# A change to a kernel

A Trainium2 kernel in Tile for eight cores. Each change is traced through the code before it is run; then its result is given, and at the end why.

## The inputs

From the reference program:

~~~python
D_MODEL = 1024
BATCH = 1
SEQ = 256
DEPTH = 2
N_A = DEPTH // 2
N_B = DEPTH - N_A
N_DENSE = (DEPTH + 1) // 2
N_MOE = DEPTH // 2
MEM_LEN = 256
HEAD_DIM = 64
MEM_HEADS = 4
MEM_DIM = MEM_HEADS * HEAD_DIM
MIX_DIM = D_MODEL - MEM_DIM
GLA_HEADS = 4
GLA_DV = MIX_DIM // GLA_HEADS
GLA_DK = GLA_DV // 2
GLA_KDIM = GLA_HEADS * GLA_DK
GLA_GATE_RANK = 16
GLA_GATE_NORM = 16.0
GLA_CHUNK = 64
DIFF_HEADS = MIX_DIM // (2 * HEAD_DIM)
DIFF_VDIM = 2 * HEAD_DIM
Q_BLOCK = 128
ROPE_THETA = 10000.0
FFN_DENSE = 2816
N_EXPERTS = 8
TOP_K = 2
FFN_EXPERT = 3584
MOE_BLOCK = 256
EPS = 1e-6
A_SPLITS = (GLA_KDIM, 2 * GLA_KDIM, 2 * GLA_KDIM + MIX_DIM, 2 * GLA_KDIM + 2 * MIX_DIM,
            2 * GLA_KDIM + 2 * MIX_DIM + GLA_GATE_RANK)
W_IN_A = 2 * GLA_KDIM + 2 * MIX_DIM + GLA_GATE_RANK + MEM_DIM
W_IN_B = MIX_DIM + MEM_DIM
kernel_name = "yoco_gla_diffattn_moe_memory"
_drawn_inputs = setup_float32
def setup_float32(seed: int = 0) -> dict:
    key = jax.random.key(0)
    ks = list(jax.random.split(key, 32))
    it = iter(ks)
    def normal(shape, scale):
        return jax.random.normal(next(it), shape, jnp.float32) * scale
    def w(shape, fan_in):
        return normal(shape, fan_in ** -0.5)
    def gain(shape):
        return 1.0 + normal(shape, 0.02)
    return {
        "x": normal((BATCH, SEQ, D_MODEL), 1.0),
        "mem": normal((BATCH, MEM_LEN, D_MODEL), 1.0),
        "g_mix": gain((DEPTH, D_MODEL)),
        "g_ffn": gain((DEPTH, D_MODEL)),
        "w_mem_kv": w((DEPTH, D_MODEL, 2 * MEM_DIM), D_MODEL),
        "w_out": w((DEPTH, D_MODEL, D_MODEL), D_MODEL),
        "w_in_a": w((N_A, D_MODEL, W_IN_A), D_MODEL),
        "w_gk_up": w((N_A, GLA_GATE_RANK, GLA_KDIM), GLA_GATE_RANK),
        "b_gk": normal((N_A, GLA_KDIM), 0.01),
        "g_gla": gain((N_A, GLA_DV)),
        "g_kv": gain((D_MODEL,)),
        "w_kv": w((D_MODEL, 2 * MIX_DIM), D_MODEL),
        "w_in_b": w((N_B, D_MODEL, W_IN_B), D_MODEL),
        "lambda_q1": normal((N_B, HEAD_DIM), 0.1),
        "lambda_k1": normal((N_B, HEAD_DIM), 0.1),
        "lambda_q2": normal((N_B, HEAD_DIM), 0.1),
        "lambda_k2": normal((N_B, HEAD_DIM), 0.1),
        "g_subln": gain((N_B, DIFF_VDIM)),
        "w_dense_gate": w((N_DENSE, D_MODEL, FFN_DENSE), D_MODEL),
        "w_dense_up": w((N_DENSE, D_MODEL, FFN_DENSE), D_MODEL),
        "w_dense_down": w((N_DENSE, FFN_DENSE, D_MODEL), FFN_DENSE),
        "w_router": w((N_MOE, D_MODEL, N_EXPERTS), D_MODEL),
        "w_exp_gate": w((N_MOE, N_EXPERTS, D_MODEL, FFN_EXPERT), D_MODEL),
        "w_exp_up": w((N_MOE, N_EXPERTS, D_MODEL, FFN_EXPERT), D_MODEL),
        "w_exp_down": w((N_MOE, N_EXPERTS, FFN_EXPERT, D_MODEL), FFN_EXPERT),
        "g_final": gain((D_MODEL,)),
    }
def setup_float32(seed=0):
    import zlib
    import numpy as np
    out = dict(_drawn_inputs(seed))
    spreads = {}
    factors = {'b_gk': 8.0, 'g_kv': 3.203, 'g_subln': 2.723, 'g_final': 2.809}
    for name, (base, spread) in spreads.items():
        noise = np.random.default_rng([zlib.crc32(name.encode()), seed]).standard_normal(out[name].shape)
        drawn = base * np.exp(spread * noise) if base else spread * noise
        out[name] = __import__('jax').numpy.asarray(drawn.astype(out[name].dtype))
    for name, factor in factors.items():
        out[name] = (out[name] * factor).astype(out[name].dtype)
    return out
def setup_inputs():
    return {k: jnp.asarray(v).astype(jnp.bfloat16) for k, v in setup_float32(0).items()}
~~~

## The kernel

This version passes the check below. Parts that the changes do not touch are left out, as marked.

~~~python
import contextlib
import math
import numpy as np
import ml_dtypes
import concourse.bass as bass
from concourse import mybir
ALL = ("core_a", "core_b", "hbm")
BF = mybir.dt.bfloat16
F32 = mybir.dt.float32
F16 = mybir.dt.float16
I32 = mybir.dt.int32
ACT = mybir.ActivationFunctionType
OP = mybir.AluOpType
AX = mybir.AxisListType
ENG = mybir.EngineType
EPS = 1e-6
GROUPS = [list(range(8))]
LAMBDA_INIT = 0.8 - 0.6 * math.exp(-0.3)
ROWS, PASSES = 88, 3
K0, KN = (0, 6), (6, 2)
KS = range(8)
def input_shard_spec():
    return {
        "w_exp_gate": (None, ALL, None, None),
        "w_exp_up": (None, ALL, None, None),
        "w_exp_down": (None, ALL, None, None),
        "w_dense_gate": (None, None, ALL),
        "w_dense_up": (None, None, ALL),
        "w_dense_down": (None, ALL, None),
        "w_out": (None, None, ALL),
        "w_in_b": (None, None, ALL),
        "w_router": (None, ALL, None),
        "w_mem_kv": (None, None, ALL),
    }
def _constants():
    f = np.zeros((8, 128, 16), np.float32)
    t = np.zeros((8, 128, 512), np.float16)
    b = np.zeros((8, 128, 64), np.float32)
    inv = (10000.0 ** (-np.arange(32, dtype=np.float32) / 32)).astype(np.float32)
    ang = np.arange(256, dtype=np.float32)[:, None] * inv[None, :]
    cos = np.cos(ang).T
    sin = np.sin(ang).T
    for c in range(8):
        diff = c < 6
        if diff:
            t[c, :, 0:256] = np.concatenate([cos, cos, cos, cos], 0)
            t[c, :, 256:512] = np.concatenate([-sin, sin, -sin, sin], 0)
        else:
            t[c, :, 0:256] = 1.0
        f[c, :, 0] = c % 2
        f[c, :, 1] = float(diff)
        f[c, :, 2] = float(not diff)
        f[c, :, 4 + c] = 1.0
        for i in range(32):
            tk = 32 * c + i
            b[c, tk % 128, 32 * (tk // 128) + i] = 1.0
    return f, t, b.astype(ml_dtypes.bfloat16)
def kernel(tc, ins, outs):
    nc = tc.nc
    V, S, P, T, Y = nc.vector, nc.scalar, nc.gpsimd, nc.tensor, nc.sync
    pid = nc.partition_id()
    head = pid // 2
    half = pid % 2
    cf_np, ct_np, cb_np = _constants()
    ct_d = nc.inline_tensor(ct_np, name="cst_f16")
    cf_d = nc.inline_tensor(cf_np, name="cst_f32")
    cb_d = nc.inline_tensor(cb_np, name="cst_bf16")
    keep = contextlib.ExitStack()
    keep.enter_context(tc.manual_schedule(engines={ENG.SP, ENG.Activation, ENG.DVE, ENG.PE, ENG.Pool}))
    pc = keep.enter_context(tc.sbuf_pool(name="pc", bufs=1))
    pe = keep.enter_context(tc.sbuf_pool(name="pe", bufs=1))
    ps = keep.enter_context(tc.psum_pool(name="ps", bufs=8))
    early = contextlib.ExitStack()
    pw = early.enter_context(tc.sbuf_pool(name="pw", bufs=1))
    pt = early.enter_context(tc.sbuf_pool(name="pt", bufs=10))
    def psum(shape, dt=F32):
        return ps.tile(shape, dt, name="ps", tag="ps")
    def mm(out, lhsT, rhs, start=True, stop=True):
        return T.matmul(out, lhsT, rhs, start=start, stop=stop)
    tags = {}
    for t, names in {
        "A": "xpo mixA yR mixB", "B": "mem x1A x2A", "C": "junk0 memT yS",
        "E": "w_qm w_q1", "F": "w_v0 w_k1", "G": "w_g0 w_v1", "D": "w_du wr", "H": "wo0 wo1", "I": "xrT x2T",
    }.items():
        for n_ in names.split():
            tags[n_] = t
    def wt(name, shape, dt=BF):
        return pw.tile(shape, dt, name=name, tag=tags.get(name, name))
    def tmp(name, shape, dt=F32):
        return pt.tile(shape, dt, name=name, tag="t")
    queue = []
    def ld(out, in_, depth=0):
        i = Y.dma_start(out=out, in_=in_)
        if depth is None:
            return
        if depth and len(queue) >= depth:
            tc.add_manual_dep(i.ins, queue[-depth], mybir.DependencyInfo(
                mybir.DependencyClass.Sync, mybir.DependencyReason.DATA))
        queue.append(i.ins.name)
    def preload(name):
        S.preload_act_table_set(name)
    preload("natural_log_exp_and_others")
    wm = pc.tile([128, 512], BF, name="wm")
    V.memset(wm[:], 1.0)
    w_dg = wt("w_dg", [128, 8, 352])
    w_du = wt("w_du", [128, 8, 352])
    w_dd = wt("w_dd", [128, 3, 1024])
    xin = ins["x"]
    xpo = wt("xpo", [128, 2, 1024])
    cb = pc.tile([128, 64], BF, name="cb")
    ident = pc.tile([128, 128], BF, name="ident")
    id16 = pc.tile([128, 128], F16, name="id16")
    identf = wt("identf", [128, 128], F32)
    triu = wt("triu", [128, 128])
    dmask = wt("dmask", [128, 128])
    selk = wt("selk", [128, 128])
    causal = wt("causal", [128, 2, 256])
    ones = wm[:, 0:128]
    P.affine_select(ident[:], ones, [[1, 128]], OP.is_equal, 0.0, base=0, channel_multiplier=-1)
    P.tensor_copy(id16[:], ident[:])
    P.affine_select(triu[:], ones, [[1, 128]], OP.is_ge, 0.0, base=0, channel_multiplier=-1)
    P.tensor_copy(dmask[:], triu[:])
    P.memset(dmask[0:64, 64:128], 0.0)
    P.tensor_copy(identf[:], ident[:])
    P.memset(selk[:], 0.0)
    P.tensor_copy(selk[64:128, 0:64], ident[64:128, 64:128])
    P.memset(causal[:], 0.0)
    P.affine_select(causal[:], causal[:], [[128, 2], [-1, 256]], OP.is_ge, -1e30, base=0, channel_multiplier=1)
    ident, triu, dmask = ident[:], triu[:], dmask[:]
    cbv = cb_d[bass.ds(pid, 1), :, :].rearrange("o p f -> (o p) f")
    cf = wt("cf", [128, 16], F32)
    ct = wt("ct", [128, 512], F16)
    gst = wt("gst", [16, 128])
    gst2 = wt("gst2", [32, 128])
    wa = ins["w_in_a"][0].rearrange("(k p) n -> p k n", p=128)
    w_gk = wt("w_gk", [128, 8, 16])
    w_qm = wt("w_qm", [128, 8, 64])
    w_k0 = wt("w_k0", [128, 8, 96])
    wgk = wt("wgk", [16, 96])
    bgk = wt("bgk", [1, 96])
    mem = wt("mem", [128, 2, 1024])
    wml = wt("wml", [128, 2, 8, 64])
    w_q0 = wt("w_q0", [128, 8, 96])
    w_v0 = wt("w_v0", [128, 8, 256])
    vrow = wt("vrow", [1, 576])
    vall = wt("vall", [128, 576])
    ggla, gsub = vall[:, 0:192], vall[:, 448:576]
    lqk = vall[:, 192:448].rearrange("p (i f) -> p i f", i=4)
    w_g0 = wt("w_g0", [128, 8, 256])
    wo0 = wt("wo0", [128, 4, 2, 128])
    wod = ins["w_out"]
# ... lines 152 to 164 left out
    tiny += [(vrow[:, 192 + 64 * i:256 + 64 * i], ins[n][:, :])
             for i, n in enumerate(["lambda_q1", "lambda_k1", "lambda_q2", "lambda_k2"])]
    tiny += [(vrow[:, 448:576], ins["g_subln"][:, :]), (gst2[0:16, :], ins["g_ffn"].rearrange("l (k p) -> (l k) p", p=128)),
             (gst2[16:24, :], ins["g_kv"].rearrange("(k p) -> k p", p=128)),
             (gst2[24:32, :], ins["g_final"].rearrange("(k p) -> k p", p=128))]
    def ld_tiny(n):
        for _ in range(n):
            ld(*tiny.pop(0), None)
# ... lines 173 to 189 left out
    for w_, d_ in ((w_dg, ins["w_dense_gate"]), (w_du, ins["w_dense_up"])):
        dv = d_[0].rearrange("(k p) n -> p k n", p=128)
        for k in range(0, 8, 2):
            ld(w_[:, k:k + 2, :], dv[:, k:k + 2, :], 6 if w_ is w_dg and k < 6 else 4)
            if smalls:
                ld(*smalls.pop(0), None)
    def load_l1():
        ld(w_q1[:], ins["w_in_b"][0].rearrange("(p k) n -> p k n", k=8), 4)
        wkv = ins["w_kv"].rearrange("(p k) n -> p k n", k=8)
# ... lines 199 to 213 left out
    weg_t = pe.tile([128, 7, 8, 512], BF, name="weg")
    weg = [weg_t[:, i] for i in range(7)]
    weu = [pe.tile([128, 8, 512], BF, name="weu%d" % i) for i in range(4)]
    def ld_gu(t, d, i):
        for k in KS:
            ld(t[:, k, :], d[:, k, 512 * i:512 * i + 512], 7)
    eps = pc.tile([128, 1], F32, name="eps")
    V.memset(eps[:], EPS)
    onesf = wt("onesf", [128, 128], F32)
    V.memset(onesf[:], 1.0)
    def warm(n):
        w_ps = psum([128, 512])
        for _ in range(n):
            mm(w_ps[:], wm[:, 0:128], wm[:])
    warm(7)
    gT = pc.tile([128, 48], F32, name="gT")
    def gains(src, a, b):
        g_ps = psum([128, b - a], BF)
        T.transpose(g_ps[:], src[:], ident[0:b - a, 0:b - a])
        V.tensor_copy(gT[:, a:b], g_ps[:])
    gains(gst, 0, 16)
    n_rs = [0]
    def rstd_of(out, ss, n, scale=None):
        n_rs[0] += 1
        t = pc.tile(list(out.shape), F32, name="rs_tmp%d" % n_rs[0])
        S.activation(t[:], ss, ACT.Ln, bias=eps[0:out.shape[0], :], scale=1.0 / n if scale is None else scale)
        S.activation(out, t[:], ACT.Exp, scale=-0.5)
    def bcast_rows(rs, name, m=128):
        dg = tmp(name + "d", [128, 2, 128], F16)
        for b in range(2):
            V.tensor_scalar(dg[:, b, :], id16[:], rs[:, b:b + 1], None, OP.mult)
        o_ps = psum([m, 256])
        mm(o_ps[:], wm[:, 0:m], dg[:].rearrange("p b f -> p (b f)"))
        o = tmp(name, [m, 256])
        S.copy(o[:], o_ps[:])
        return o
    iota_i = pc.tile([128, 96], I32, name="iota_i")
    P.iota(iota_i[:], [[1, 96]], base=1, channel_multiplier=0)
    iota = pc.tile([128, 96], F32, name="iota")
# ... lines 253 to 257 left out
    r0 = wt("r0", [128, 2], F32)
    S.activation(junk0[:], xpo[:, 1, :], ACT.Square, accum_out=ss0[:, 1:2])
    S.activation(junk0[:], xpo[:, 0, :], ACT.Square, accum_out=ss0[:, 0:1])
    rstd_of(r0[:], ss0[:], 1024)
    tps = {}
    for b in (1, 0):
        tp = tps[b] = psum([128, 8, 128], BF)
        for k in KS:
            T.transpose(tp[:, k, :], xpo[:, b, 128 * k:128 * k + 128], ident)
    def hg(b):
        for k0 in (0, 4):
            V.tensor_tensor(hgT[:, k0:k0 + 4, 128 * b:128 * b + 128], tps[b][:, k0:k0 + 4, :],
                            gT[:, k0:k0 + 4].unsqueeze(2).broadcast_to([128, 4, 128]), OP.mult)
    hg(1)
    hg(0)
# ... lines 273 to 277 left out
    for b in range(2):
        tp = psum([128, 8, 128], BF)
        for k in KS:
            T.transpose(tp[:, k, :], mem[:, b, :].rearrange("p (c k) -> p k c", k=8)[:, k, :], ident)
        mts.append(tp)
    rb0 = bcast_rows(r0, "rb0", 16)
    for b in range(2):
        S.copy(memT[:, :, 128 * b:128 * b + 128], mts[b][:])
    gl_ps = psum([16, 256])
    for k in KS:
# ... lines 288 to 293 left out
    z_ps = psum([96, 256])
    mm(z_ps[:], wgk[:], gl[:], True, False)
    mm(z_ps[:], bgk[:], wm[0:1, 0:256], False, True)
    kv_ps = psum([128, 256])
    for k in KS:
# ... lines 299 to 301 left out
    ze = tmp("ze", [96, 256])
    S.activation(ze[:], za[:], ACT.Exp, scale=-1.0)
    zl = tmp("zl", [96, 256])
    S.activation(zl[:], ze[:], ACT.Ln, bias=1.0)
    kvb = wt("kvb", [128, 256], F16)
    S.copy(kvb[:], kv_ps[:])
    qm = wt("qm", [64, 128], F16)
    S.copy(qm[:], qm_ps[:])
    kT_ps = psum([96, 256])
    for k in KS:
        mm(kT_ps[:], w_k0[:, k, :], hgT[:, k, :], k == 0, k == 7)
    qT_ps = psum([96, 128])
    for k in KS:
        mm(qT_ps[:], w_q0[:, k, :], hgT[:, k, 128:256], k == 0, k == 7)
    def collect(n, *tiles):
        return tc.collective(replica_groups=GROUPS, shared_outs=list(tiles), sems=n)
    def exchange(cc, sems, pairs):
        incs = []
        for sem, (kind, dst, src, pat) in zip(sems, pairs):
            incs.append(cc.remote_dma_broadcast_einops(dst, src, remote_sem=sem, **{kind: pat},
                                                       **({"sizes": {"k": 8}} if pat is REMAP else {})))
        for sem, inc, (kind, dst, src, pat) in zip(sems, incs, pairs):
            cc.wait_inc(sem, inc, acquire=[dst])
    GATHER = "R p f -> S p R f"
    REMAP = "R (a k) f -> S (R a) k f"
    QS = 96 ** -0.5
# ... lines 328 to 335 left out
    kvm = wt("kvm", [128, 8, 256], F16)
    with collect(1, kvm[:]) as cc:
        exchange(cc, cc.sems, [("repeat", kvm[:], kvb[:], GATHER)])
    gk = tmp("gk", [96, 256])
    V.scalar_tensor_tensor(gk[:], z_ps[:], 0.0, zl[:], OP.min, OP.subtract)
    B = tmp("B", [96, 256])
    for b in (1, 0):
        V.tensor_tensor_scan(B[:, 128 * b:128 * b + 128], onesf[0:96, :], gk[:, 128 * b:128 * b + 128], 0.0, OP.mult, OP.add)
    I16 = 1.0 / 16.0
    Bo = B[:, 128:256]
    Bc = tmp("Bc", [96, 128])
    V.tensor_tensor(Bc[:].rearrange("p (c t) -> p c t", c=2), Bo.rearrange("p (c t) -> p c t", c=2),
                    B[:, 159:224:64].unsqueeze(2).broadcast_to([96, 2, 64]), OP.subtract)
    pb = wt("pb", [96, 1], F32)
    V.tensor_scalar(pb[:], B[:, 127:128], I16, None, OP.mult)
# ... lines 351 to 453 left out
    with collect(3, mixA[:], x1A[:], ssA1[:]) as cc:
        exchange(cc, cc.sems[:1], [("repeat", mixA[:], mixT[:].rearrange("p b f -> p (b f)"), GATHER)])
# ... lines 456 to 477 left out
        x1p = x1_ps[:].rearrange("p a t -> p (a t)")
        def sumsq_part(x_ps, name):
            sq = wt("sq_" + name, [128, 256])
            S.activation(sq[:], x_ps, ACT.Square)
            s_ps = psum([128, 2])
            for b in range(2):
                mm(s_ps[:, b:b + 1], sq[:, 128 * b:128 * b + 128], ones[:, 0:1])
            s_ = wt("ssp_" + name, [128, 2], F32)
            S.copy(s_[:], s_ps[:])
            return s_
# ... lines 488 to 492 left out
        exchange(cc, cc.sems[1:], [("repeat", x1A[:], x1g[:], GATHER), ("repeat", ssA1[:], ssp1[:], GATHER)])
# ... lines 494 to 512 left out
    warm(12)
    def rstd_gathered(ssA, name):
        s_ = wt("ssum_" + name, [128, 2], F32)
        V.tensor_reduce(s_[:], ssA[:].rearrange("p r b -> p b r"), AX.X, OP.add)
        r_ = wt("rs_" + name, [128, 2], F32)
        rstd_of(r_[:], s_[:], 1024)
        return r_
    rs1 = rstd_gathered(ssA1, "x1")
    M = (128, 128, 96)
# ... lines 522 to 545 left out
    y_ps = [psum([128, 2, 256]) for j in range(4)]
# ... lines 547 to 551 left out
    for j in range(4):
        if j % 2:
            S.copy(yS[:, 2 * j:2 * j + 2, :], y_ps[j][:])
        else:
            V.tensor_copy(yS[:, 2 * j:2 * j + 2, :], y_ps[j][:])
    wr = wt("wr", [128, 2, 8, 128], F16)
    for i, src in enumerate((w_qh, w_kh)):
        s4 = src[:].rearrange("p k (a b c) -> p (k a) b c", a=2, b=2)
        d4 = wr[:, i].rearrange("p k (a b c) -> p (k a) b c", a=2, b=2)
        for bb in range(2):
            S.copy(d4[:, :, bb, :], s4[:, :, 1 - bb, :])
    yR = wt("yR", [128, 8, 256], F16)
    x2A = wt("x2A", [128, 8, 256], F16)
    ssA2 = wt("ssA2", [128, 8, 2], F32)
    with collect(3, yR[:], x2A[:], ssA2[:]) as cc:
        exchange(cc, cc.sems[:1], [("rearrange", yR[:], yS[:], "R p S f -> S p R f")])
        wo1 = wt("wo1", [128, 8, 128])
        ld(wo1[:], wod[1].rearrange("(p k) n -> p k n", k=8), 7)
# ... lines 570 to 574 left out
        for a in range(2):
            sel_m = selk[64:128, :] if a == 0 else ident[64:128, :]
            mm(KM_ps[:], sel_m, kv1[64:128, a, :], a == 0, a == 1)
        KM = wt("KM", [128, 256], F16)
        V.tensor_scalar(KM[:], KM_ps[:], ism, None, OP.mult)
        VM_ps = psum([128, 2, 2, 64], F16)
        for b in range(2):
            for a in range(2):
                T.transpose(VM_ps[:, b, a, :], kv1[64:128, 2 + a, 128 * b:128 * b + 128],
                            id16[64:128, 64:128])
        VM = wt("VM", [128, 2, 128], F16)
        V.tensor_scalar(VM[:], VM_ps[:].rearrange("p b a f -> p b (a f)"), ism, None, OP.mult)
# ... lines 587 to 592 left out
        V.tensor_tensor(nlam[:], lam[:, 1:2], lam[:, 0:1], OP.subtract)
        V.tensor_scalar(nlam[:], nlam[:], -LAMBDA_INIT, isd, OP.add, OP.mult)
        V.tensor_scalar(nlam[:], nlam[:], ism, None, OP.add)
        x2_ps = psum([128, 256])
        mm(x2_ps[:], identf[:], x1T[:], True, False)
        warm(6)
        for r in KS:
            mm(x2_ps[:], ident, yR[:, r, :], False, r == 7)
        x2b = wt("x2b", [128, 256], F16)
        V.tensor_copy(x2b[:], x2_ps[:])
        ssp2 = sumsq_part(x2_ps[:], "x2")
        x2T = wt("x2T", [128, 256], F32)
        V.tensor_copy(x2T[:], x2_ps[:])
        exchange(cc, cc.sems[1:], [("repeat", x2A[:], x2b[:], REMAP), ("repeat", ssA2[:], ssp2[:], GATHER)])
    warm(9)
    def proj(w, add=None):
        o = psum([128, 256])
        for k in KS:
            mm(o[:], w[:, k, :], x2A[:, k, :], k == 0, k == 7 and add is None)
        if add is not None:
            mm(o[:], id16[:], add[:], False, True)
        return o
    ka = proj(w_kh, KM)
    kr = psum([128, 256])
# ... lines 617 to 619 left out
    rsd = wt("rsd", [128, 2], F32)
    V.tensor_scalar(rsk[:], rs2[:], isd, ism, OP.mult, OP.add)
    for k in KS:
        mm(kr[:], wr[:, 1, k, :], x2A[:, k, :], k == 0, k == 7)
# ... lines 624 to 637 left out
    V.tensor_tensor(t2[0][:], kr[:], sr[:], OP.mult)
    V.tensor_tensor(K1[:], t1[0][:], t2[0][:], OP.add)
    V.tensor_tensor(t2[1][:], qr[:], ct[:, 256:512], OP.mult)
    V.tensor_tensor(Q1[:], t1[1][:], t2[1][:], OP.add)
    v_pss = []
    for b in range(2):
        v_ps = psum([128, 128])
        for k in KS:
            mm(v_ps[:], x2A[:, k, 128 * b:128 * b + 128], w_vh[:, k, :], k == 0, False)
        mm(v_ps[:], id16[:], VM[:, b, :], False, True)
        v_pss.append(v_ps)
    V1 = wt("V1", [128, 2, 4, 64], F16)
    for b in range(2):
        v2 = v_pss[b][:].rearrange("p (h f) -> p h f", h=2)
        S.activation(V1[:, b, 0:4:3, :], v2, ACT.Copy, scale=rsk[:, b:b + 1])
        S.activation(V1[:, b, 1, :], v2[:, 1, :], ACT.Copy, scale=rsd[:, b:b + 1])
        S.activation(V1[:, b, 2, :], v2[:, 0, :], ACT.Copy, scale=rsd[:, b:b + 1])
    mx1 = wt("mx1", [128, 4], F32)
    sm1 = wt("sm1", [128, 4], F32)
    smn = wt("smn", [128, 4], F32)
    sps, pTs, p1s = {}, {}, {}
    for qb in range(2):
        for a in range(2):
            s_ps = sps[2 * qb + a] = psum([128, 256])
            mm(s_ps[:], ident, causal[:, qb, :], True, False)
    for qb in range(2):
        for a in range(2):
            s_ps = sps[2 * qb + a]
            mm(s_ps[:], Q1[64 * a:64 * a + 64, 128 * qb:128 * qb + 128], K1[64 * a:64 * a + 64, :], False, True)
            V.reduce_max(mx1[:, 2 * qb + a:2 * qb + a + 1], s_ps[:], AX.X)
        m2 = mx1[:, 2 * qb:2 * qb + 2]
        V.tensor_scalar(m2, m2, sc2[:, qb:qb + 1], -1.0, OP.mult, OP.mult)
        for a in range(2):
            n = 2 * qb + a
            p1 = p1s[n] = wt("p%d" % n, [128, 256], F16)
            S.activation(p1[:], sps[n][:], ACT.Exp, bias=mx1[:, n:n + 1], scale=sc2[:, qb:qb + 1], accum_out=sm1[:, n:n + 1])
    warm(3)
    mixT1_ps = psum([128, 2, 128], F16)
    mixT1 = wt("mixT1", [128, 2, 128], F16)
    o1s, ods, fos = {}, {}, {}
    for qb in range(2):
        for a in range(2):
            n = 2 * qb + a
            pT_ps = psum([128, 2, 128], F16)
            for b in range(2):
                T.transpose(pT_ps[:, b, :], p1s[n][:, 128 * b:128 * b + 128], id16[:])
            pT = pTs[n] = wt("pT%d" % n, [128, 2, 128], F16)
            V.tensor_copy(pT[:], pT_ps[:])
        m2 = sm1[:, 2 * qb:2 * qb + 2]
        V.reciprocal(m2, m2)
        warm(1)
        V.tensor_tensor(smn[:, qb:qb + 1], sm1[:, 2 * qb + 1:2 * qb + 2], nlam[:], OP.mult)
    for qb in range(2):
# ... lines 691 to 695 left out
    for qb in range(2):
        n = 2 * qb
        ot = tmp("ot", [128, 128])
        S.activation(ot[:], o1s[n + 1][:], ACT.Copy, scale=smn[:, qb:qb + 1])
        od = ods[qb] = tmp("od", [128, 128])
        V.scalar_tensor_tensor(od[:], o1s[n][:], sm1[:, n:n + 1], ot[:], OP.mult, OP.add)
    warm(3)
    for qb in range(2):
        sso = wt("sso%d" % qb, [128, 1], F32)
        S.activation(junk[:, 0:128], ods[qb][:], ACT.Square, accum_out=sso[:])
        fo = fos[qb] = wt("fo%d" % qb, [128, 1], F32)
        S.activation(sso[:], sso[:], ACT.Ln, bias=eps[:], scale=1.0 / 128)
        S.activation(fo[:], sso[:], ACT.Exp, scale=nh[:])
        mo = wt("mo%d" % qb, [128, 128], F16)
        V.scalar_tensor_tensor(mo[:], ods[qb][:], fo[:], gv[:], OP.mult, OP.mult)
        T.transpose(mixT1_ps[:, qb, :], mo[:], id16[:])
    V.tensor_copy(mixT1[:], mixT1_ps[:])
    x3T_ps = psum([128, 256])
    mm(x3T_ps[:], identf[:], x2T[:], True, False)
    x3t_ps = [psum([128, 128]) for b in range(2)]
    for b in range(2):
        mm(x3t_ps[b][:], x2T[:, 128 * b:128 * b + 128], identf[:], True, False)
    warm(5)
    mixB = wt("mixB", [128, 8, 256], F16)
    x3A = pc.tile([128, 8, 256], F16, name="x3A")
    lgA = wt("lgA", [128, 8, 18], F32)
    with collect(3, mixB[:], lgA[:], x3A[:]) as cc:
        exchange(cc, cc.sems[:1], [("repeat", mixB[:], mixT1[:].rearrange("p b f -> p (b f)"), REMAP)])
        for k in KS:
            mm(x3T_ps[:], wo1[:, k, :], mixB[:, k, :], False, k == 7)
        x3T = wt("x3T", [128, 256], F32)
        V.tensor_copy(x3T[:], x3T_ps[:])
        lg = wt("lg", [128, 2, 9], F32)
        for b in range(2):
            for k in KS:
                mm(x3t_ps[b][:], mixB[:, k, 128 * b:128 * b + 128], wo1[:, k, :], False, k == 7)
            S.activation(junk[:, 0:128], x3t_ps[b][:], ACT.Square, accum_out=lg[:, b, 8:9])
        lp_ps = psum([128, 2, 8])
        for b in range(2):
# ... lines 735 to 737 left out
        for b in range(2):
            V.tensor_copy(x3b[:, 128 * b:128 * b + 128], x3t_ps[b][:])
        warm(11)
        exchange(cc, cc.sems[1:], [("repeat", lgA[:], lg[:].rearrange("p b f -> p (b f)"), GATHER), ("repeat", x3A[:], x3b[:], GATHER)])
    lt = wt("lt", [128, 2, 9], F32)
    V.tensor_reduce(lt[:], lgA[:].rearrange("p r (b f) -> p b f r", b=2), AX.X, OP.add)
    r3 = pc.tile([128, 2], F32, name="r3")
    rstd_of(r3[:].unsqueeze(2), lt[:, :, 8:9], 1024)
    gate = pc.tile([128, 2], F32, name="gate")
    sel = pc.tile([128, 2], BF, name="sel")
    selr = wt("selr", [128, 2], F32)
    t8 = pc.tile([128, 2, 8], F32, name="t8")
    le = pc.tile([128, 2], F32, name="le")
    ex = pc.tile([128, 4], F32, name="ex")
    nl1 = pc.tile([128, 2], F32, name="nl1")
# ... lines 753 to 757 left out
    V.tensor_copy(sel[:], selr[:])
    cnt_ps = psum([128, 1])
    pos_ps = psum([128, 2])
    mm(cnt_ps[:], ones, sel[:, 0:1], True, False)
    mm(cnt_ps[:], ones, sel[:, 1:2], False, True)
    mm(pos_ps[:, 0:1], triu, sel[:, 0:1])
    mm(pos_ps[:, 1:2], triu, sel[:, 1:2], True, False)
    mm(pos_ps[:, 1:2], ones, sel[:, 0:1], False, True)
    cnt_i = pc.tile([128, 1], I32, name="cnt_i")
    pass_f = pc.tile([128, 1], F32, name="pass_f")
    V.tensor_scalar(pass_f[:], cnt_ps[:], ROWS + 0.5, 1.0, OP.is_gt, OP.add)
    for i in range(2, PASSES):
        V.scalar_tensor_tensor(pass_f[:], cnt_ps[:], i * ROWS + 0.5, pass_f[:], OP.is_gt, OP.add)
    V.tensor_copy(cnt_i[:], pass_f[:])
    pos = pc.tile([128, 2], F32, name="pos")
    V.tensor_tensor(pos[:], pos_ps[:, 0:2], selr[:], OP.mult)
    Dr = pc.tile([128, 2, ROWS], F16, name="Dr")
    def rows():
        for b in range(2):
            V.tensor_scalar(Dr[:, b, :], iota[:, 0:ROWS], pos[:, b:b + 1], r3[:, b:b + 1], OP.is_equal, OP.mult)
    rows()
    exd = pc.tile([128, 2], F32, name="exd")
    Dg = pc.tile([128, 2, ROWS], BF, name="Dg")
    early.close()
    pd = keep.enter_context(tc.sbuf_pool(name="pd", bufs=1, reuse_waits="tile"))
    for i in (4, 5, 6):
        weu.append(pd.tile([128, 8, 512], BF, name="weu%d" % i))
        ld_gu(weu[i], eud, i)
    wed = [[pd.tile([128, 14, 128 * kn], BF, name="wed%d%d" % (n, q)) for q in range(2)] for n, kn in enumerate(KN)]
    for n, kn in enumerate(KN):
        for q in range(2):
            cuts = range(0, 15, 2) if n == 0 else (0, 7, 14) if q == 0 else (0, 6, 10, 14)
            for a, b in zip(cuts, cuts[1:]):
                ld(wed[n][q][:, a:b, :], edd[:, 14 * q + a:14 * q + b, 128 * K0[n]:128 * (K0[n] + kn)],
                   max(4, 6 - a // 2) if n == q == 0 else 4)
    xsT = pd.tile([128, 8, 96], BF, name="xsT")
    DgT = pd.tile([96, 256], BF, name="DgT")
    hE = pd.tile([128, 28, 96], BF, name="hE")
    sgE = [pd.tile([128, 384], F32, name="sgE%d" % i) for i in range(2)]
    ysb = pd.tile([96, 1024], BF, name="ysb")
    yT = pd.tile([128, 8, 96], BF, name="yT")
    oS = [pd.tile([128, 8, 32 * kn], BF, name="oS%d" % n) for n, kn in enumerate(KN)]
    w0 = weg[0].rearrange("p k f -> p (k f)")
    oR = [w0[:, 256 * K0[n]:256 * (K0[n] + kn)].rearrange("p (s f) -> p s f", s=8) for n, kn in enumerate(KN)]
    yA = weg_t[0:32, 1:3].rearrange("p i k f -> p (i k f)").rearrange("p (r f) -> p r f", r=8)
    for n in range(2):
        P.memset(oS[n][:], 0.0)
    x3v = x3A[:].rearrange("p r (b f) -> p r b f", b=2)
    selm = cb[:]
    warm(3)
    passes = nc.values_load(cnt_i[0:1, 0:1], min_val=1, max_val=PASSES)
    V.tensor_scalar(nl1[:], t8[:, :, 0], -1.0, None, OP.mult)
    V.tensor_tensor(nl1[:], nl1[:], r3[:], OP.mult)
    for b in range(2):
        S.activation(ex[:, b:b + 1], t8[:, b, 1:2], ACT.Exp, bias=nl1[:, b:b + 1], scale=r3[:, b:b + 1])
        S.activation(ex[:, 2 + b:3 + b], le[:, b:b + 1], ACT.Exp, bias=nl1[:, b:b + 1], scale=r3[:, b:b + 1])
    preload("silu_and_others")
    xr = pd.tile([128, 8, 32], F16, name="xr")
    def gates_T(w):
        dt_ps = psum([128, 2, 128], BF)
        for b in range(2):
            T.transpose(dt_ps[0:w, b, :], Dg[:, b, 0:w], ident)
        V.tensor_copy(DgT[0:w, :], dt_ps[0:w].rearrange("p b f -> p (b f)"))
    def residual():
        xr_ps = psum([128, 8, 32])
        for k in KS:
            for b in range(2):
                mm(xr_ps[:, k, :], x3v[:, k, b, :], selm[:, 32 * b:32 * b + 32], b == 0, b == 1)
        S.copy(xr[:], xr_ps[:])
    def gate_up(w, h):
        for i in (0, 4):
            xs_ps = psum([128, 4, w])
            for jj in range(4):
                for b in range(2):
                    mm(xs_ps[:, jj, :], x3v[:, i + jj, b, :], Dr[:, b, 0:w], b == 0, b == 1)
            V.tensor_tensor(xsT[:, i:i + 4, 0:w], xs_ps[:],
                            gT[:, 24 + i:28 + i].unsqueeze(2).broadcast_to([128, 4, w]), OP.mult)
        V.tensor_scalar(exd[:], ex[:, 0:2], 1.0, None, OP.add)
        V.reciprocal(exd[:], exd[:])
        V.tensor_tensor(gate[:], exd[:], ex[:, 2:4], OP.mult)
        for b in range(2):
            V.tensor_scalar(Dg[:, b, :], iota[:, 0:w], pos[:, b:b + 1], gate[:, b:b + 1], OP.is_equal, OP.mult)
        for i in range(7):
            G_ps = psum([128, 4, w])
            U_ps = psum([128, 4, w])
            for wgt, o in ((weg, G_ps), (weu, U_ps)):
                for c in range(4):
                    for k in KS:
                        mm(o[:, c, :], wgt[i][:, k, 128 * c:128 * c + 128], xsT[:, k, 0:w], k == 0, k == 7)
            if i == 1:
                gates_T(w)
            if i == 2:
                V.tensor_scalar(pos[:], pos[:], float(ROWS), None, OP.subtract)
                rows()
            gs = sgE[i % 2][:, 0:4 * w].rearrange("p (a f) -> p a f", a=4)
            S.activation(gs, G_ps[:], ACT.Silu)
            V.tensor_tensor(h[:, 4 * i:4 * i + 4, 0:w], gs, U_ps[:], OP.mult)
    def down(n, w, h, between=()):
        if n:
            y_ps = [psum([128, 128 * KN[1]])]
        else:
            y_ps = [psum([128, 3, w]) for _ in range(2)]
        for i in range(28):
            for at, f in between:
                if i == at:
                    f()
            if n:
                mm(y_ps[0][0:w, :], h[:, i, 0:w], wed[1][i // 14][:, i % 14, :], i == 0, i == 27)
            else:
                for k in range(6):
                    mm(y_ps[k // 3][:, k % 3, :], wed[0][i // 14][:, i % 14, 128 * k:128 * k + 128], h[:, i, 0:w],
                       i == 0 and k % 3 == 0, i == 27 and k % 3 == 2)
        if n:
            V.tensor_copy(ysb[0:w, 768:1024], y_ps[0][0:w, :])
        else:
            S.copy(yT[:, 0:3, 0:w], y_ps[0][:])
            V.tensor_copy(yT[:, 3:6, 0:w], y_ps[1][:])
    def rows_first(w):
        y_ps = [psum([128, 3, 128], BF) for _ in range(2)]
        for k in range(6):
            T.transpose(y_ps[k // 3][0:w, k % 3, :], yT[:, k, 0:w], ident)
        for e, q in ((S.copy, 0), (V.tensor_copy, 1)):
            e(ysb[0:w, 384 * q:384 * q + 384], y_ps[q][0:w].rearrange("p k f -> p (k f)"))
    def combine(n, w):
        kn = KN[n]
        ov = oS[n][:].rearrange("p s (k t) -> p k s t", k=kn)
        for k in range(0, kn, 2):
            c_ps = psum([128, 2, 256])
            for kk in range(2):
                c = 128 * (K0[n] + k + kk)
                mm(c_ps[:, kk, :], ysb[0:w, c:c + 128], DgT[0:w, :])
            V.tensor_tensor(ov[:, k:k + 2], c_ps[:].rearrange("p k (s t) -> p k s t", s=8), ov[:, k:k + 2], OP.add)
    residual()
    w = ROWS
    loop = tc.For_i(0, passes, iteration_sync="reg_based", keep_semaphores=True)
    with loop:
        gate_up(w, hE)
        down(0, w, hE)
        down(1, w, hE, ((4, lambda: rows_first(w)), (9, lambda: combine(0, w))))
        combine(1, w)
    preload("natural_log_exp_and_others")
    cc = keep.enter_context(collect(3, oR[0], oR[1], yA))
    inc = []
    for n in range(2):
        inc.append(cc.remote_dma_broadcast_einops(oR[n], oS[n][:], remote_sem=cc.sems[n], rearrange="R p S f -> S p R f"))
    for n in range(2):
        cc.wait_inc(cc.sems[n], inc[n], acquire=[oR[n]])
    sqf = pd.tile([128, 8, 32], BF, name="sqf")
    yf = pd.tile([128, 8, 32], F16, name="yf")
    sf_ps = psum([32, 1])
    yt_ps = [psum([32, kn, 128], F16) for kn in KN]
    for n, kn in enumerate(KN):
        m = slice(K0[n], K0[n] + kn)
        xf_ps = psum([128, kn, 32])
        o = xf_ps[:].rearrange("p k t -> p (k t)")
        mm(o, id16[:], xr[:, m, :].rearrange("p k t -> p (k t)"), True, False)
        for r in KS:
            mm(o, ident, oR[n][:, r, :], False, r == 7)
        S.activation(sqf[:, m], xf_ps[:], ACT.Square)
        for k in range(kn):
            mm(sf_ps[:], sqf[:, K0[n] + k, :], ones[:, 0:1], n == 0 and k == 0, n == 1 and k == kn - 1)
        V.tensor_tensor(yf[:, m], xf_ps[:], gT[:, 40 + K0[n]:40 + K0[n] + kn].unsqueeze(2).broadcast_to([128, kn, 32]), OP.mult)
        for k in range(kn):
            T.transpose(yt_ps[n][:, k, :], yf[:, K0[n] + k, :], id16[:])
    rf = pd.tile([32, 1], F32, name="rf")
    rstd_of(rf[:], sf_ps[:], 1024)
    yt = pd.tile([32, 1024], BF, name="yt")
    V.tensor_scalar(yt[:, 0:768], yt_ps[0][:].rearrange("p k f -> p (k f)"), rf[:], None, OP.mult)
    S.activation(yt[:, 768:1024], yt_ps[1][:].rearrange("p k f -> p (k f)"), ACT.Copy, scale=rf[:])
    exchange(cc, cc.sems[2:], [("repeat", yA, yt[:], GATHER)])
    Y.dma_start(out=outs[0][0].rearrange("(r p) d -> p r d", r=8), in_=yA)
    tc.clear_semaphores(loop.semaphores)
    keep.close()
~~~

## The check

Each version is built for the chip and then run in the instruction-level simulator with its race detector on. The run must end, and the outputs must be finite and agree with the reference within bounds. A version can fail by a data race, a semaphore race, a deadlock, NaN or inf, wrong values, a read of memory that it has not written, or a refusal by the build. The simulator fills memory that was never written with NaN and refuses most reads of bytes that still belong to an earlier tile. Tile gives a tile its slot at its first write; tiles of one tag take their slots in the order in which the code first writes them, while other ready work may be reordered; a deadlock over slots is found when the kernel is built.

## Change 1, to the kernel above

~~~diff
--- before.py
+++ after.py
@@ -17,7 +17,7 @@
 GROUPS = [list(range(8))]
 LAMBDA_INIT = 0.8 - 0.6 * math.exp(-0.3)
 ROWS, PASSES = 88, 3
-K0, KN = (0, 6), (6, 2)
+K0, KN = (0, 7), (7, 1)
 KS = range(8)
 def input_shard_spec():
     return {
@@ -69,12 +69,12 @@
     keep.enter_context(tc.manual_schedule(engines={ENG.SP, ENG.Activation, ENG.DVE, ENG.PE, ENG.Pool}))
     pc = keep.enter_context(tc.sbuf_pool(name="pc", bufs=1))
     pe = keep.enter_context(tc.sbuf_pool(name="pe", bufs=1))
-    ps = keep.enter_context(tc.psum_pool(name="ps", bufs=8))
     early = contextlib.ExitStack()
+    pools = [early.enter_context(tc.psum_pool(name="ps", bufs=8))]
     pw = early.enter_context(tc.sbuf_pool(name="pw", bufs=1))
     pt = early.enter_context(tc.sbuf_pool(name="pt", bufs=10))
     def psum(shape, dt=F32):
-        return ps.tile(shape, dt, name="ps", tag="ps")
+        return pools[0].tile(shape, dt, name="ps", tag="ps")
     def mm(out, lhsT, rhs, start=True, stop=True):
         return T.matmul(out, lhsT, rhs, start=start, stop=stop)
     tags = {}
@@ -110,6 +110,7 @@
     cb = pc.tile([128, 64], BF, name="cb")
     ident = pc.tile([128, 128], BF, name="ident")
     id16 = pc.tile([128, 128], F16, name="id16")
+    zero = pc.tile([128, 512], BF, name="zero")
     identf = wt("identf", [128, 128], F32)
     triu = wt("triu", [128, 128])
     dmask = wt("dmask", [128, 128])
@@ -124,6 +125,7 @@
     P.tensor_copy(identf[:], ident[:])
     P.memset(selk[:], 0.0)
     P.tensor_copy(selk[64:128, 0:64], ident[64:128, 64:128])
+    P.memset(zero[:], 0.0)
     P.memset(causal[:], 0.0)
     P.affine_select(causal[:], causal[:], [[128, 2], [-1, 256]], OP.is_ge, -1e30, base=0, channel_multiplier=1)
     ident, triu, dmask = ident[:], triu[:], dmask[:]
@@ -779,6 +781,8 @@
     exd = pc.tile([128, 2], F32, name="exd")
     Dg = pc.tile([128, 2, ROWS], BF, name="Dg")
     early.close()
+    pools[0] = keep.enter_context(tc.psum_pool(name="ps2", bufs=4, reuse_waits="tile"))
+    pcm = keep.enter_context(tc.psum_pool(name="pcm", bufs=1, reuse_waits="tile"))
     pd = keep.enter_context(tc.sbuf_pool(name="pd", bufs=1, reuse_waits="tile"))
     for i in (4, 5, 6):
         weu.append(pd.tile([128, 8, 512], BF, name="weu%d" % i))
@@ -795,16 +799,15 @@
     hE = pd.tile([128, 28, 96], BF, name="hE")
     sgE = [pd.tile([128, 384], F32, name="sgE%d" % i) for i in range(2)]
     ysb = pd.tile([96, 1024], BF, name="ysb")
-    yT = pd.tile([128, 8, 96], BF, name="yT")
+    yT = pd.tile([128, 7, 96], BF, name="yT")
     oS = [pd.tile([128, 8, 32 * kn], BF, name="oS%d" % n) for n, kn in enumerate(KN)]
     w0 = weg[0].rearrange("p k f -> p (k f)")
     oR = [w0[:, 256 * K0[n]:256 * (K0[n] + kn)].rearrange("p (s f) -> p s f", s=8) for n, kn in enumerate(KN)]
-    yA = weg_t[0:32, 1:3].rearrange("p i k f -> p (i k f)").rearrange("p (r f) -> p r f", r=8)
-    for n in range(2):
-        P.memset(oS[n][:], 0.0)
     x3v = x3A[:].rearrange("p r (b f) -> p r b f", b=2)
     selm = cb[:]
-    warm(3)
+    comb = [pcm.tile([128, 2, 256], F32, name="comb%d" % i) for i in range(4)]
+    for c in comb:
+        mm(c[:].rearrange("p k t -> p (k t)"), ident, zero[:], True, False)
     passes = nc.values_load(cnt_i[0:1, 0:1], min_val=1, max_val=PASSES)
     V.tensor_scalar(nl1[:], t8[:, :, 0], -1.0, None, OP.mult)
     V.tensor_tensor(nl1[:], nl1[:], r3[:], OP.mult)
@@ -856,7 +859,7 @@
         if n:
             y_ps = [psum([128, 128 * KN[1]])]
         else:
-            y_ps = [psum([128, 3, w]) for _ in range(2)]
+            y_ps = [psum([128, m, w]) for m in (4, 3)]
         for i in range(28):
             for at, f in between:
                 if i == at:
@@ -864,67 +867,80 @@
             if n:
                 mm(y_ps[0][0:w, :], h[:, i, 0:w], wed[1][i // 14][:, i % 14, :], i == 0, i == 27)
             else:
-                for k in range(6):
-                    mm(y_ps[k // 3][:, k % 3, :], wed[0][i // 14][:, i % 14, 128 * k:128 * k + 128], h[:, i, 0:w],
-                       i == 0 and k % 3 == 0, i == 27 and k % 3 == 2)
+                for k in range(7):
+                    mm(y_ps[k // 4][:, k % 4, :], wed[0][i // 14][:, i % 14, 128 * k:128 * k + 128], h[:, i, 0:w],
+                       i == 0 and k % 4 == 0, i == 27 and k in (3, 6))
         if n:
-            V.tensor_copy(ysb[0:w, 768:1024], y_ps[0][0:w, :])
+            V.tensor_copy(ysb[0:w, 896:1024], y_ps[0][0:w, :])
         else:
-            S.copy(yT[:, 0:3, 0:w], y_ps[0][:])
-            V.tensor_copy(yT[:, 3:6, 0:w], y_ps[1][:])
+            S.copy(yT[:, 0:4, 0:w], y_ps[0][:])
+            V.tensor_copy(yT[:, 4:7, 0:w], y_ps[1][:])
     def rows_first(w):
-        y_ps = [psum([128, 3, 128], BF) for _ in range(2)]
-        for k in range(6):
-            T.transpose(y_ps[k // 3][0:w, k % 3, :], yT[:, k, 0:w], ident)
-        for e, q in ((S.copy, 0), (V.tensor_copy, 1)):
-            e(ysb[0:w, 384 * q:384 * q + 384], y_ps[q][0:w].rearrange("p k f -> p (k f)"))
+        for e, a, b in ((S.copy, 0, 4), (V.tensor_copy, 4, 7)):
+            y_ps = psum([128, b - a, 128], BF)
+            for k in range(a, b):
+                T.transpose(y_ps[0:w, k - a, :], yT[:, k, 0:w], ident)
+            e(ysb[0:w, 128 * a:128 * b], y_ps[0:w].rearrange("p k f -> p (k f)"))
     def combine(n, w):
-        kn = KN[n]
-        ov = oS[n][:].rearrange("p s (k t) -> p k s t", k=kn)
-        for k in range(0, kn, 2):
-            c_ps = psum([128, 2, 256])
-            for kk in range(2):
-                c = 128 * (K0[n] + k + kk)
-                mm(c_ps[:, kk, :], ysb[0:w, c:c + 128], DgT[0:w, :])
-            V.tensor_tensor(ov[:, k:k + 2], c_ps[:].rearrange("p k (s t) -> p k s t", s=8), ov[:, k:k + 2], OP.add)
+        for k in range(K0[n], K0[n] + KN[n]):
+            mm(comb[k // 2][:, k % 2, :], ysb[0:w, 128 * k:128 * k + 128], DgT[0:w, :], False, k % 2 == 1)
+    def sums(n):
+        ov = oS[n][:].rearrange("p s (k t) -> p k s t", k=KN[n])
+        for j, k in enumerate(range(0, KN[n], 2)):
+            c, m = K0[n] + k, min(2, KN[n] - k)
+            (S.copy if j % 2 == 0 and n == 0 else V.tensor_copy)(
+                ov[:, k:k + m], comb[c // 2][:, c % 2:c % 2 + m, :].rearrange("p k (s t) -> p k s t", s=8))
     residual()
     w = ROWS
     loop = tc.For_i(0, passes, iteration_sync="reg_based", keep_semaphores=True)
     with loop:
         gate_up(w, hE)
         down(0, w, hE)
-        down(1, w, hE, ((4, lambda: rows_first(w)), (9, lambda: combine(0, w))))
+        down(1, w, hE, ((8, lambda: rows_first(w)), (16, lambda: combine(0, w))))
         combine(1, w)
     preload("natural_log_exp_and_others")
-    cc = keep.enter_context(collect(3, oR[0], oR[1], yA))
+    yA = [pd.tile([128, 2, 128 * kn + 2 * n], F16, name="yA%d" % n) for n, kn in enumerate(KN)]
+    cc = keep.enter_context(collect(4, oR[0], oR[1], yA[0][:], yA[1][:]))
     inc = []
     for n in range(2):
+        sums(n)
         inc.append(cc.remote_dma_broadcast_einops(oR[n], oS[n][:], remote_sem=cc.sems[n], rearrange="R p S f -> S p R f"))
     for n in range(2):
         cc.wait_inc(cc.sems[n], inc[n], acquire=[oR[n]])
     sqf = pd.tile([128, 8, 32], BF, name="sqf")
     yf = pd.tile([128, 8, 32], F16, name="yf")
+    yt = [pd.tile([32, 128 * kn + 2 * n], F16, name="yt%d" % n) for n, kn in enumerate(KN)]
     sf_ps = psum([32, 1])
-    yt_ps = [psum([32, kn, 128], F16) for kn in KN]
     for n, kn in enumerate(KN):
         m = slice(K0[n], K0[n] + kn)
-        xf_ps = psum([128, kn, 32])
-        o = xf_ps[:].rearrange("p k t -> p (k t)")
-        mm(o, id16[:], xr[:, m, :].rearrange("p k t -> p (k t)"), True, False)
+        xf_ps = comb[n][:].rearrange("p k t -> p (k t)")[:, 0:32 * kn]
+        xf = xf_ps.rearrange("p (k t) -> p k t", t=32)
+        mm(xf_ps, id16[:], xr[:, m, :].rearrange("p k t -> p (k t)"), True, False)
         for r in KS:
-            mm(o, ident, oR[n][:, r, :], False, r == 7)
-        S.activation(sqf[:, m], xf_ps[:], ACT.Square)
+            mm(xf_ps, ident, oR[n][:, r, :], False, r == 7)
+        S.activation(sqf[:, m], xf, ACT.Square)
+        V.tensor_tensor(yf[:, m], xf, gT[:, 40 + K0[n]:40 + K0[n] + kn].unsqueeze(2).broadcast_to([128, kn, 32]), OP.mult)
         for k in range(kn):
             mm(sf_ps[:], sqf[:, K0[n] + k, :], ones[:, 0:1], n == 0 and k == 0, n == 1 and k == kn - 1)
-        V.tensor_tensor(yf[:, m], xf_ps[:], gT[:, 40 + K0[n]:40 + K0[n] + kn].unsqueeze(2).broadcast_to([128, kn, 32]), OP.mult)
+        yt_ps = psum([32, kn, 128], F16)
         for k in range(kn):
-            T.transpose(yt_ps[n][:, k, :], yf[:, K0[n] + k, :], id16[:])
-    rf = pd.tile([32, 1], F32, name="rf")
-    rstd_of(rf[:], sf_ps[:], 1024)
-    yt = pd.tile([32, 1024], BF, name="yt")
-    V.tensor_scalar(yt[:, 0:768], yt_ps[0][:].rearrange("p k f -> p (k f)"), rf[:], None, OP.mult)
-    S.activation(yt[:, 768:1024], yt_ps[1][:].rearrange("p k f -> p (k f)"), ACT.Copy, scale=rf[:])
-    exchange(cc, cc.sems[2:], [("repeat", yA, yt[:], GATHER)])
-    Y.dma_start(out=outs[0][0].rearrange("(r p) d -> p r d", r=8), in_=yA)
+            T.transpose(yt_ps[:, k, :], yf[:, K0[n] + k, :], id16[:])
+        if n:
+            V.tensor_copy(yt[n][:, 0:128], yt_ps[:, 0, :])
+            rstd_of(yt[n][:, 128:130].bitcast(F32), sf_ps[:], 1024)
+        else:
+            S.copy(yt[n][:], yt_ps[:].rearrange("p k f -> p (k f)"))
+    inc = []
+    for n in range(2):
+        inc.append(cc.remote_dma_broadcast_einops(yA[n][:], yt[n][:], remote_sem=cc.sems[2 + n],
+                                                  repeat="R (a k) f -> S (R a) k f", sizes={"k": 2}))
+    for n in range(2):
+        cc.wait_inc(cc.sems[2 + n], inc[n], acquire=[yA[n][:]])
+    yo = pd.tile([128, 2, 1024], BF, name="yo")
+    for k in range(2):
+        rf = yA[1][:, k, 128:130].bitcast(F32)
+        V.tensor_scalar(yo[:, k, 0:896], yA[0][:, k, :], rf, None, OP.mult)
+        S.activation(yo[:, k, 896:1024], yA[1][:, k, 0:128], ACT.Copy, scale=rf)
+        Y.dma_start(out=outs[0][0].rearrange("(p k) d -> p k d", k=2)[:, k, :], in_=yo[:, k, :])
     tc.clear_semaphores(loop.semaphores)
     keep.close()
~~~

### Trace

1. Hunks in order.
 - `K0, KN` become (0,7),(7,1): shapes of `wed`, `oS`, `oR`, `down`.
 - The PSUM pool moves into `early`, held in `pools[0]`.
 - New `zero` [128,512] BF, set by Pool.
 - After `early.close()`: `ps2` (4 banks), `pcm` (1 buf, four `comb` tiles).
 - `yT` shrinks; the `yA` view of `weg`, the `oS` memsets and `warm(3)` go; `comb` is initialised by matmuls.
 - `down`, `rows_first`, `combine` are rewritten; `sums` is new; split points become 8 and 16.
 - Tail: `yA` is two F16 tiles, four semaphores; `xf` lies in `comb[0]`, `comb[1]`; rstd travels in `yt[1]`; `yo` is stored by two DMAs.

2. PSUM banks. `comb` tiles are 2x256x4 = 2048 B each, so four banks, plus `bufs=4`: eight in all. Do old tiles still occupy them? `cnt_ps` and `pos_ps` are read into `pass_f` and `pos` before `early.close()`, and both pools carry `reuse_waits="tile"`, so first writes wait for the old tiles' accessors. No later line names an old tile.

3. Four rotating slots: can they jam? `gate_up` holds `G_ps` and `U_ps`; at i=1 `gates_T` adds `dt_ps`, released by the `DgT` copy. While trip i's pair is read by Silu and the product, trip i+1's pair takes the other two; at i=1 `dt_ps` waits for pair 0's readers, which need nothing later on PE. `down(0)` takes two, `down(1)` one throughout, and `rows_first` takes its two one after the other. At most three are needed together in `down(1)`. The tail holds `sf_ps` plus one `yt_ps` per n. Every awaited release depends on earlier work only.

4. Does `combine` accumulate on defined data? `mm(c[:]..., ident, zero[:], True, False)` writes all 512 columns by 128 partitions, setting every bit. Writer of `zero` is `P.memset(zero[:], 0.0)`. Then `mm(comb[k // 2][:, k % 2, :], ..., False, ...)`: k=0 goes to comb[0] half 0, k=3 to comb[1] half 1, k=6 to comb[3] half 0, k=7 (from `combine(1)`) to half 1. No start=True touches these banks until the tail, so on the chip passes 1 to 3 add. The Trainium skill's PSUM page says `last_mm` has no observable effect on hardware, so on the chip the stop at odd k does not end the sum.

5. `down(0)` groups. At i=0, start is set for k=0 and k=4, the first write of each bank; k=1,2,3 and 5,6 find cleared bits and overwrite, on disjoint columns. At i=14 `wed[0][1][:,0]` is used with no start; at i=27 the last. Indices: k=6 gives y_ps[1][:,2], inside 3. Bytes: 4x88x4 = 1408, one bank. The copies fill `yT` 0:4 and 4:7, matching its seven slots.

6. `ysb` coverage. `rows_first` writes columns 0:512 and 512:896 at i=8; `combine(0)` at i=16 reads up to 896; `down(1)` writes 896:1024 before `combine(1)` reads 896:1024. `DgT[0:w]` comes from `gates_T` at i=1. Rows 0:88 are all written. The open `y_ps` of `down(1)` has its own bank, so the transposes' starts cannot clear it.

7. Removed memsets of `oS`. `sums(0)` runs k=0,2,4,6: c the same, m=2,2,2,1, on S,V,S,V; comb[3] is read at half 0. `sums(1)`: k=0, c=7, comb[3][:,1:2] on V. All seven and one slots are written before each send, and no `+=` read of `oS` remains. S and V never share a bank here.

8. Reuse of `comb` in the tail. n=0 writes comb[0] columns 0:224 with start; its reader was `sums(0)` j=0. n=1 writes comb[1] 0:32; its reader was j=1. These are same-tile dependencies that Tile orders. `oR[0]` spans 0:1792 of `w0`, `oR[1]` 1792:2048, s=8 each; rhs [128,224] keeps the (k t) order of `oS`. `weg[0]` is last read inside the loop, before the collective opens.

9. Final exchange. Source row 2a+k of core R goes to partition 16R+a, slot k, so token 32R+2a+k = 2p+k. The output view `"(p k) d -> p k d"` agrees. Semaphores 2 and 3 each have one send and one wait, with `acquire` on its tile; 0 and 1 were used by `oR`. `collect(4, ...)` asks for four.

10. rstd in an F16 tile. `yt[1]` is [32,130]; bytes 256:260 are written by `rstd_of` through an F32 bitcast, columns 0:128 by V, so all bytes sent are written. On receipt offsets are 256 and 260+256 = 516, both multiples of 4. Could the bits trip a finiteness test? The low half seen as F16 may spell NaN, but no arithmetic instruction reads these columns as F16: `yA[1][:, k, 0:128]` excludes them and `rf` is F32. The DMA has equal dtypes and moves bytes. The printed lines do not show whether a simulator check inspects DMA payloads by dtype; a remaining doubt.

11. Ranges and operands. `yt_ps` is 7x128x2 = 1792 B. `yt` is now unscaled, F16 as `yf` already was, so nothing new overflows. `tensor_scalar` and `activation` take [128,1] F32 pointers. The vector multiply has one PSUM input.

12. Space after `early.close()`. pe: 57344+32768 = 90112. pd: weu 24576, wed 57344, xsT 1536, DgT 512, hE 5376, sgE 3072, ysb 2048, yT 1344, oS 4096, xr 512, sqf and yf 1024, yt 2080, yA 4128, yo 4096 (padded to 32): 111744. pc: wm 1024, cb 128, ident and id16 512, zero 1024, gT 192, iota pair 768, x3A 4096, Dr and Dg 704, small printed tiles near 608: 9056. Sum 210912 against about 208 KiB: about 1,900 B remain. Lines left out may hold a few more small pc tiles, unlikely that many. The early phase gains 1024 B; its total cannot be formed.

13. Weighing. Riskiest new access is accumulation into `comb` across trips, closed on the chip by the full-bank `zero` matmul with start and by no other start there. Residual doubts are the tight space and F32 bits in an F16 payload. The forecast is that the version should pass.

Verdict before the run: it passes the check (chance of passing: 72 in 100).

### Result

The version produced NaN or inf.

~~~text
concourse.bass_interp.WorkerFailure: Worker process crashed during simulation: 3 (exit code 1), 8 (exit code 1)
Worker 3 raised bass_rust.NonfiniteError: yt1_2104 has 1 nan elements, 0.02403846153846154%
(The other workers' errors are in this exception's `raised`, and on stderr.)
~~~

## Trying a fix

Step 10 raised this doubt. `yt1_2104` is `yt[1]`, [32, 130] F16: one of 4160 elements is 0.024038 %, hence one NaN half of the F32 `rstd` in columns 128:130. The payload needs finite F16 numbers; a high part and remainder supply them, replacing both bitcasts.

~~~diff
--- before.py
+++ after.py
@@ -928,5 +928,8 @@
         if n:
             V.tensor_copy(yt[n][:, 0:128], yt_ps[:, 0, :])
-            rstd_of(yt[n][:, 128:130].bitcast(F32), sf_ps[:], 1024)
+            rso = pd.tile([32, 1], F32, name="rso")
+            rstd_of(rso[:], sf_ps[:], 1024)
+            V.tensor_copy(yt[n][:, 128:129], rso[:])
+            V.tensor_tensor(yt[n][:, 129:130], rso[:], yt[n][:, 128:129], OP.subtract)
         else:
             S.copy(yt[n][:], yt_ps[:].rearrange("p k f -> p (k f)"))
@@ -938,6 +941,8 @@
         cc.wait_inc(cc.sems[2 + n], inc[n], acquire=[yA[n][:]])
     yo = pd.tile([128, 2, 1024], BF, name="yo")
+    rfs = pd.tile([128, 2], F32, name="rfs")
+    V.tensor_tensor(rfs[:], yA[1][:, :, 128], yA[1][:, :, 129], OP.add)
     for k in range(2):
-        rf = yA[1][:, k, 128:130].bitcast(F32)
+        rf = rfs[:, k:k + 1]
         V.tensor_scalar(yo[:, k, 0:896], yA[0][:, k, :], rf, None, OP.mult)
         S.activation(yo[:, k, 896:1024], yA[1][:, k, 0:128], ACT.Copy, scale=rf)
~~~

Both scale columns now hold finite F16 numbers, and their sum restores the factor to far below the output's BF16 rounding. Shapes, semaphores and byte counts of the exchange stay. `rso` and `rfs` take about 64 bytes per partition, which step 12's margin covers. The main risk is a second fault in the final exchange or store, which the crash may have hidden, or values outside the bounds. Chance of passing: 86 in 100.

The patched version passed the check.

The pass confirms that the F32 word in the F16 payload was the fault; the changed hunks were not tested apart, and the patched version was not run on a chip. The patch quiets the check, since the old bytes already carried the right factor. It gives up the exact F32 word for a sum of two F16 parts and adds three vector instructions. The NaN half can only be the low one: the high half, seen as F16, has all five exponent bits set only for magnitudes of 2^121 and up.

## Why change 1 failed

The check tested `yt[1]` as F16, the dtype of the view `yt[n][:]` through which the send reads it, although `rf` takes columns 128:130 as F32 on receipt; the message shows this by counting one NaN among 4160 F16 elements. An F16 with all five exponent bits set and a nonzero mantissa is NaN: 2046 of 65536 patterns, about 3%. Before the change `rf` stayed on its core as F32, and `yt` was sent already scaled, in BF.

On a chip only the checker objects: the equal-dtype DMA moves bytes, and `rf` reads them as F32.

The trace in hindsight. Step 10 reached the place and asked the right question: "Could the bits trip a finiteness test? The low half seen as F16 may spell NaN". It then leaned on "no arithmetic instruction reads these columns as F16", which covers arithmetic operands and not `remote_dma_broadcast_einops(yA[n][:], yt[n][:], ...)`, where the tile goes whole under its F16 dtype.

The odds were not counted: 32 rows on each of eight cores make 256 low halves, each with about a 3% chance if its bits are spread evenly. A hit was nearly certain if such tiles are tested, yet step 13 left it as a residual doubt beside the space sum.

The terms in step 12 add up to 210912 bytes, and the run got past the build, as did the patched version with two more small tiles.

To carry over. When a change keeps the bits of one dtype in a tile declared in another float dtype, and an instruction or a DMA takes them in the declared dtype, count how often they spell a nonfinite value there, because this check can refuse them even if the final reader restores the right dtype. A finite F16 value and its F16 remainder carry such a factor without nonfinite patterns.
